# A change to a kernel

A Trainium2 kernel in raw Bass. Each change is traced through the code before it is run; then its result is given, and at the end why.

## The inputs

From the reference program:

~~~python
D_MODEL = 1024
BATCH = 1
SEQ = 256
DEPTH = 2
CHUNK = 64
PLE_DIM = 256
EPS = 1e-6
N_EVEN = (DEPTH + 1) // 2
N_ODD = DEPTH // 2
MIX_WIDTH = D_MODEL
A_HEADS = 8
A_HEAD_DIM = MIX_WIDTH // 2 // A_HEADS
A_WIDTH = A_HEADS * A_HEAD_DIM
GMLP_BLOCK = 128
B_WIDTH = MIX_WIDTH - A_WIDTH
CONV_W = 3
AB_IN = 2 * A_WIDTH + 3 * B_WIDTH
C_HEAD_DIM = 128
C_HEADS = D_MODEL // C_HEAD_DIM
C_WIDTH = C_HEADS * C_HEAD_DIM
D_FF = ((8 * D_MODEL // 3 + 127) // 128) * 128
N_EXPERTS = 8
TOP_K = 2
E_FF = 7 * D_MODEL // 2
kernel_name = "hybrid_gmlp_shortconv_hgrn2_moe_trunk"
_drawn_inputs = setup_inputs
def setup_inputs(seed: int = 0) -> dict:
    key = jax.random.key(seed)
    ks = iter(jax.random.split(key, 32))
    f32 = jnp.float32
    def nrm(shape, scale):
        return jax.random.normal(next(ks), shape, f32) * scale
    return {
        "x": nrm((BATCH, SEQ, D_MODEL), 1.0),
        "p": nrm((DEPTH, BATCH, SEQ, PLE_DIM), 1.0),
        "norm_g": 1.0 + nrm((DEPTH, 4, D_MODEL), 0.1),
        "w_in_ab": nrm((N_EVEN, D_MODEL, AB_IN), D_MODEL ** -0.5),
        "a_ln_g": 1.0 + nrm((N_EVEN, A_WIDTH), 0.1),
        "a_ln_b": nrm((N_EVEN, A_WIDTH), 0.1),
        "a_ws": nrm((N_EVEN, A_HEADS, GMLP_BLOCK, GMLP_BLOCK), GMLP_BLOCK ** -0.5),
        "a_bs": 1.0 + nrm((N_EVEN, A_HEADS, GMLP_BLOCK), 0.1),
        "b_conv": nrm((N_EVEN, CONV_W, B_WIDTH), CONV_W ** -0.5),
        "w_out_ab": nrm((N_EVEN, MIX_WIDTH, D_MODEL), MIX_WIDTH ** -0.5),
        "ffn_w_gu": nrm((N_EVEN, D_MODEL, 2 * D_FF), D_MODEL ** -0.5),
        "ffn_w_down": nrm((N_EVEN, D_FF, D_MODEL), D_FF ** -0.5),
        "w_in_c": nrm((N_ODD, D_MODEL, 4 * C_WIDTH), D_MODEL ** -0.5),
        "lb_param": nrm((DEPTH, C_WIDTH), 0.5),
        "c_onorm_g": 1.0 + nrm((N_ODD, C_WIDTH), 0.1),
        "w_out_c": nrm((N_ODD, C_WIDTH, D_MODEL), C_WIDTH ** -0.5),
        "w_router": nrm((N_ODD, D_MODEL, N_EXPERTS), D_MODEL ** -0.5),
        "b_router": nrm((N_ODD, N_EXPERTS), 0.01),
        "e_w_gu": nrm((N_ODD, N_EXPERTS, D_MODEL, 2 * E_FF), D_MODEL ** -0.5),
        "e_w_down": nrm((N_ODD, N_EXPERTS, E_FF, D_MODEL), E_FF ** -0.5),
        "ple_w_proj": nrm((DEPTH, PLE_DIM, D_MODEL), PLE_DIM ** -0.5),
        "ple_w_gate": nrm((DEPTH, D_MODEL, D_MODEL), D_MODEL ** -0.5),
    }
def setup_inputs(seed=0):
    import zlib
    import numpy as np
    out = dict(_drawn_inputs(seed))
    spreads = {}
    factors = {}
    for name, (base, spread) in spreads.items():
        noise = np.random.default_rng([zlib.crc32(name.encode()), seed]).standard_normal(out[name].shape)
        drawn = base * np.exp(spread * noise) if base else spread * noise
        out[name] = __import__('jax').numpy.asarray(drawn.astype(out[name].dtype))
    for name, factor in factors.items():
        out[name] = (out[name] * factor).astype(out[name].dtype)
    return out
~~~

## The kernel

This version passes the check below. Parts that the changes do not touch are left out, as marked.

~~~python
from contextlib import ExitStack
import concourse.bass as bass
from concourse import mybir
ALU = mybir.AluOpType
ACT = mybir.ActivationFunctionType
AXX = mybir.AxisListType.X
F32 = mybir.dt.float32
F32R = mybir.dt.float32r
BF16 = mybir.dt.bfloat16
I32 = mybir.dt.int32
U8 = mybir.dt.uint8
P = 128
RING = 6
RAW = 3
GW = 2048
HW = GW // 2
N = 512
EPS = 1e-6
V_N00, V_N02, V_N10, V_N12, V_LB0, V_LB1, V_ABS, V_CONV, V_ROWS = 0, 8, 16, 24, 32, 40, 48, 56, 68
def trunk(nc, x_d, p_d, norm_g, w_in_ab, a_ln_g, a_ln_b, a_ws, a_bs, b_conv, w_out_ab, ffn_w_gu,
          ffn_w_down, w_in_c, lb_param, c_onorm_g, w_out_c, w_router, b_router, e_w_gu, e_w_down,
          ple_w_proj, ple_w_gate, out_d):
    _, SEQ, D = x_d.shape
    T = SEQ // P
    KT = D // P
    HK = KT // 2
    FF = ffn_w_down.shape[1]
    FB = FF // 256
    E = e_w_down.shape[1]
    EF = e_w_down.shape[2]
    EU = EF // N
    ITEM = 6 * EU
    XTRA = T * P * 2 // (P + 1)
    ITEMS = E + XTRA
    HEADS, HD = 8, 128
    AH, AD = a_ws.shape[1], a_ln_g.shape[1] // a_ws.shape[1]
    AW = AH * AD
    G_AB = 0
    G_OUT = G_AB + 2 * 5
    G_FFN = G_OUT + 4
    G_PLE0 = G_FFN + 3 * FB
    G_INC = G_PLE0 + 5
    G_OUTC = G_INC + 16
    G_MOE = G_OUTC + 4
    assert G_MOE % RING == 0 and ITEM % RING == 0 and G_MOE % RAW == 0
    with ExitStack() as ctx:
        def sb(name, shape, dt=F32):
            return ctx.enter_context(nc.sbuf_tensor(name, shape, dt))
        def sem(name):
            return ctx.enter_context(nc.semaphore(name))
        raw = sb("raw", [P, RAW, GW])
        w_hi = sb("w_hi", [P, RING, GW], F32R)
        w_lo = sb("w_lo", [P, RING, GW], F32R)
        x = sb("x", [P, T, D])
        xn = sb("xn", [P, T, D])
        xT_hi = sb("xT_hi", [P, KT, SEQ], F32R)
        xT_lo = sb("xT_lo", [P, KT, SEQ], F32R)
        gain = sb("gain", [P, D])
        hT_hi = sb("hT_hi", [P, N], F32R)
        hT_lo = sb("hT_lo", [P, N], F32R)
        SC = sb("SC", [P, 9 * 1024 + 8])
        ident = sb("ident", [P, P])
        ones = sb("ones", [P, P])
        before = sb("before", [P, P])
# ... lines 65 to 67 left out
        junk = sb("junk", [P, T * D], BF16)
        vcol = sb("vcol", [P, V_ROWS])
# ... lines 70 to 72 left out
        ss = sb("ss", [P, 8])
        nr = sb("nr", [P, 3, 16])
        lbc = sb("lbc", [P, 4, HEADS])
        rt = sb("rt", [P, 384])
# ... lines 77 to 80 left out
        PS = ctx.enter_context(nc.psum_tensor("PS", [P, 8, N], F32))
        def area(k, n=1):
            return SC[:, 1024 * k:1024 * (k + n)]
# ... lines 84 to 95 left out
        conv = area(6).rearrange("p (k s) -> p k s", k=HK)
# ... lines 97 to 102 stand in the diff
        pgate = area(6, 2)
# ... lines 104 to 112 left out
        oo = area(0, 2).rearrange("p (t n) -> p t n", t=T)
        osq = area(2, 2)
        gg = xn
# ... lines 116 to 137 stand in the diff
        gate_act = sem("gate_act")
        f_evac, q_evac, i_evac, g_evac = (
            sem("f_evac"), sem("q_evac"), sem("i_evac"), sem("g_evac"))
# ... lines 141 to 143 left out
        o_done, o_sq, o_ready = sem("o_done"), sem("o_sq"), sem("o_ready")
# ... lines 145 to 150 left out
        act_step, dve_step, pool_step = sem("act_step"), sem("dve_step"), sem("pool_step")
# ... lines 152 to 154 left out
        def _(sp):
            def load(g, src, turns=0):
                for s in range(2):
                    part = slice(s * HW, (s + 1) * HW)
                    if g >= RAW:
# ... lines 160 to 166 stand in the diff
                    load(g, w_in_ab[2 * c + h])
# ... lines 168 to 233 left out
        def _(pool):
            count = [0]
            def step(ins):
                count[0] += 1
                ins.then_inc(pool_step, 1)
                pool.wait_ge(pool_step, count[0])
# ... lines 240 to 260 left out
            for n, v in enumerate(gains):
# ... lines 262 to 266 left out
                if n == 4:
                    pool.dma_start(pn[:, :, :], p_d[1, 0].rearrange("(t p) n -> p t n", p=P)).then_inc(p_full, 16)
        @block.tensor
        def _(pe):
            def split_matmul(out, a_hi, a_lo, b_hi, b_lo, start, stop):
# ... lines 272 to 295 stand in the diff
            pe.wait_ge(ws_full, 16)
# ... lines 297 to 307 stand in the diff
            for k in range(HK):
# ... lines 309 to 329 left out
            for k in range(HK):
                for t in range(T):
                    c = (k % 2) * SEQ + t * P
                    m = pe.transpose(PS[:, 2 + k // 2, c:c + P], ya[:, t, k * P:(k + 1) * P], ident[:, :])
# ... lines 334 to 343 stand in the diff
            def ffn_gu(g, turns=0):
                half_granule(g, 0, 0, True, False, turns)
                half_granule(g + 1, 0, 1, False, True, turns)
            def ffn_turn(n):
                pe.wait_ge(h_ready, n)
                hv = hh.rearrange("p (t q r) -> p t r q", t=T, r=2)
                for r in range(2):
                    for t in range(T):
# ... lines 352 to 358 stand in the diff
                    for c in range(2):
# ... lines 360 to 380 stand in the diff
                    pe.wait_ge(acc_done, last_item * T + 3 * T)
                for kk in range(2):
                    for t in range(T):
                        c = (kk * T + t) * P
                        m = pe.transpose(PS[:, 3, c:c + P], pn[:, t, kk::2], ident[:, :])
                m.then_inc(pT_psum, 1)
                pe.wait_ge(pT_ready, layer + 1)
                for kk in range(2):
                    pe.wait_ge(lo_done, turns * 2 * RING + (2 * g + kk + 1))
                    for c in range(2):
                        for t in range(T):
                            a = slice((kk * T + t) * P, (kk * T + t + 1) * P)
                            w = slice(kk * D + c * N, kk * D + (c + 1) * N)
# ... lines 394 to 408 stand in the diff
                    pe.wait_ge(*evac)
                half_granule(G_INC + n, c % 2, h, h == 0, h == 1)
# ... lines 411 to 417 left out
            def level(n):
                pe.wait_ge(qk_ready, n + 1)
                for hd in range(HEADS):
                    for t in range(T):
                        tok = slice(t * P, (t + 1) * P)
                        c = (hd % 2) * SEQ + t * P
# ... lines 424 to 431 stand in the diff
            turn_heads(f_nat, fT_psum)
# ... lines 433 to 460 left out
            for t in range(T):
                for hd in range(HEADS):
                    o = PS[:, 2 * t + hd // 4, (hd % 4) * P:(hd % 4 + 1) * P]
                    m = pe.matmul(o, attn[:, hd, t, :], iv[:, t, hd * HD:(hd + 1) * HD], start=True, stop=(t == 0),
                                  skip_group_check=True)
# ... lines 466 to 483 stand in the diff
                                     wr_hi[:, k, :], wr_lo[:, k, :], k == 0, k == KT - 1)
# ... lines 485 to 573 left out
            last_item = pe.value_load(itab[0:1, 0:1], min_val=E - 1, max_val=ITEMS - 1)
# ... lines 575 to 578 left out
            item(last_item, True)
# ... lines 580 to 586 stand in the diff
                for s in range(2):
                    part = slice(s * HW, (s + 1) * HW)
                    if g >= RING:
                        act.wait_ge(used, turns * 2 * RING + (2 * (g - RING) + s + 1))
                    act.wait_ge(raw_full[g % RAW][s], turns * (16 * RING // RAW) + 16 * (g // RAW + 1))
                    act.activation(w_hi[:, g % RING, part], raw[:, g % RAW, part], ACT.Copy).then_inc(hi_done, 1)
            def product(g, turns=0):
                act.wait_ge(used, turns * 2 * RING + 2 * g)
# ... lines 595 to 633 stand in the diff
            product(G_AB + 2)
# ... lines 635 to 642 left out
            act.activation(cT[:, :, 2:SEQ + 2], PS[:, 2:4, :].rearrange("p b (k s) -> p (b k) s", k=2),
                           ACT.Copy).then_inc(cT_ready, 1)
# ... lines 645 to 662 stand in the diff
            def hT(n):
                act.wait_ge(hT_psum, n)
                act.activation(hT_hi[:, :], PS[:, 2, :], ACT.Copy).then_inc(hT_act, 1)
# ... lines 666 to 669 left out
            with act.Fori(0, (FB - 1) // 2) as it:
                for j in range(2):
                    hi(21 + 3 * j, it)
                    hi(22 + 3 * j, it)
                    product(G_FFN + 4 + 3 * j, it)
# ... lines 675 to 701 stand in the diff
            his(59, 61)
            product(G_INC + 4)
            act.activation(f_nat[:, :, N:D], PS[:, 2:4, :], ACT.Copy).then_inc(f_evac, 1)
# ... lines 705 to 727 left out
            act.activation(gg[:, :, 0:N], PS[:, 0:2, :], ACT.Silu).then_inc(g_evac, 1)
            his(70, 72)
# ... lines 730 to 745 stand in the diff
                act.wait_ge(gat_done, n * 2)
                for k in range(KT):
                    m = act.activation(xT_hi[:, k, 0:P], PS[:, 6 + k // 4, (k % 4) * P:(k % 4 + 1) * P], ACT.Copy,
                                       scale=vcol[:, V_N12 + k:V_N12 + k + 1])
# ... lines 750 to 789 left out
            with act.Fori(0, last_item) as i:
# ... lines 791 to 802 stand in the diff
            def step(ins):
                count[0] += 1
                ins.then_inc(dve_step, 1)
                dve.wait_ge(dve_step, count[0])
            def lo(g, turns=0):
                for s in range(2):
                    part = slice(s * HW, (s + 1) * HW)
                    dve.wait_ge(hi_done, turns * 2 * RING + (2 * g + s + 1))
                    dve.tensor_tensor(w_lo[:, g % RING, part], raw[:, g % RAW, part], w_hi[:, g % RING, part].bitcast(F32),
                                      ALU.subtract).then_inc(lo_done, 1)
# ... lines 813 to 869 stand in the diff
            l0, l1 = vcol[:, V_LB0:V_LB0 + 8], vcol[:, V_LB1:V_LB1 + 8]
# ... lines 871 to 873 left out
            dve.sem_inc(exp_ask, 1)
            dve.wait_ge(s_wr, 1)
            dve.tensor_tensor(wr_lo[:, :, :], wr[:, :, :], wr_hi[:, :, :].bitcast(F32), ALU.subtract).then_inc(s_wr, 1)
# ... lines 877 to 884 stand in the diff
            step(dve.tensor_tensor(xr_, ii, ir, ALU.bitwise_xor))
# ... lines 886 to 911 left out
            dve.wait_ge(used, 2 * (G_AB + 6))
            dve.tensor_tensor(xb, PS[:, 4:6, :], xb, ALU.mult).then_inc(c_ready, 1)
# ... lines 914 to 920 stand in the diff
            step(dve.tensor_tensor(vc, vc, lng.unsqueeze(1).broadcast_to([P, T, AW]), ALU.mult))
            dve.tensor_tensor(vc, vc, lnb.unsqueeze(1).broadcast_to([P, T, AW]), ALU.add).then_inc(vn_ready, 1)
# ... lines 923 to 925 left out
            for tap in range(3):
                for k in range(HK):
# ... lines 928 to 931 left out
                    else:
                        m = dve.scalar_tensor_tensor(out=conv[:, k, :], in0=src, scalar=w, in1=conv[:, k, :],
                                                     op0=ALU.mult, op1=ALU.add)
# ... lines 935 to 941 stand in the diff
                cols = slice(h * AD, (h + 1) * AD)
# ... lines 943 to 957 stand in the diff
                dve.tensor_tensor(hh.rearrange("p (t n) -> p t n", t=T), sg.rearrange("p (t n) -> p t n", t=T),
# ... lines 959 to 971 left out
            def pT(n):
# ... lines 973 to 995 stand in the diff
# ... lines 996 to 1035 left out
            dve.sem_inc(qk_ready, 1)
            dve.wait_ge(g_evac, 2)
            dve.wait_ge(gain_full, 48)
# ... lines 1039 to 1058 stand in the diff
            pair = rt[:, 128:128 + E * E].rearrange("p (a b) -> p a b", a=E)
# ... lines 1060 to 1187 left out
            item(last_item, True)
# ... lines 1189 to 1198 stand in the diff
def granules(w, sides=1, columns=512):
# ... lines 1200 to 1228 left out
~~~

## The check

Each version is built for the chip and then run in the instruction-level simulator with its race detector on. The run must end, and the outputs must be finite and agree with the reference within bounds. A version can fail by a data race, a semaphore race, a deadlock, NaN or inf, wrong values, a read of memory that it has not written, or a refusal by the build. The simulator fills memory that was never written with NaN and refuses most reads of bytes that still belong to an earlier tile.

## Change 1, to the kernel above

~~~diff
--- before.py
+++ after.py
@@ -97,6 +97,7 @@
         ybT = area(7).rearrange("p (k s) -> p k s", k=HK)
         uu = xn[:, 0, :].rearrange("p (t n) -> p t n", t=T)
         ya = xn[:, 1, :].rearrange("p (t n) -> p t n", t=T)
+        yg = (area(5).rearrange("p (c n) -> p c n", c=2), area(8).rearrange("p (c n) -> p c n", c=2))
         sg = SC[:, 3 * 1024:3 * 1024 + N]
         hh = SC[:, 3 * 1024 + N:4 * 1024]
         pn = SC[:, 4 * 1024 + 512:5 * 1024].rearrange("p (t n) -> p t n", t=T)
@@ -116,22 +117,25 @@
         acc = area(0, 2).rearrange("p (t n) -> p t n", t=T)
         ye_hi, ye_lo = xT_hi[:, :, P:2 * P], xT_lo[:, :, P:2 * P]
         sel = SC[:, 4 * 1024:4 * 1024 + T * P].rearrange("p (t c) -> p t c", t=T)
+        x_full = [sem(f"x_full{t}") for t in range(T)]
         raw_full = [(sem(f"raw_full{i}a"), sem(f"raw_full{i}b")) for i in range(RAW)]
         hi_done, lo_done, used = sem("hi_done"), sem("lo_done"), sem("used")
         gain_full, gain_free = sem("gain_full"), sem("gain_free")
-        x_full, small_full, ws_full, ln_full, p_full = (
-            sem("x_full"), sem("small_full"), sem("ws_full"), sem("ln_full"), sem("p_full"))
+        small_full, ws_full, ln_full, p_full = (
+            sem("small_full"), sem("ws_full"), sem("ln_full"), sem("p_full"))
         consts, seg_in = sem("consts"), sem("seg_in")
         s_vT, s_vcol, s_wsT, s_wsE, s_wr = sem("vrow_turned"), sem("vcol_ready"), sem("ws_turned"), sem("wsT_ready"), sem("wr_split")
         xT_psum, xT_act, xT_ready = sem("xT_psum"), sem("xT_act"), sem("xT_ready")
         xn_ready = sem("xn_ready")
         ss_ready, rstd_ready = sem("ss_ready"), sem("rstd_ready")
+        y_squared, weighed = sem("y_squared"), sem("weighed")
         x_ready = sem("x_ready")
         v_gelu, vn_ready, xb_ready, c_ready, bg_ready, u_ready = (
             sem("v_gelu"), sem("vn_ready"), sem("xb_ready"), sem("c_ready"), sem("bg_ready"), sem("u_ready"))
         cT_psum, cT_ready, bgT_psum, yb_ready, gm_done, ya_ready = (
             sem("cT_psum"), sem("cT_ready"), sem("bgT_psum"), sem("yb_ready"), sem("gm_done"), sem("ya_ready"))
-        yT_psum, ybT_hi = sem("yT_psum"), sem("ybT_hi")
+        yT_psum, ybT_ready, yb_act, ya_act, yaT_ready = sem("yT_psum"), sem("ybT_ready"), sem("yb_act"), sem("ya_act"), sem("yaT_ready")
+        y_tile0 = sem("y_tile0")
         silu_done, h_ready, cur_step = sem("silu_done"), sem("h_ready"), sem("cur_step")
         hT_psum, hT_act, hT_ready = sem("hT_psum"), sem("hT_act"), sem("hT_ready")
         pT_psum, pT_act, pT_ready = sem("pT_psum"), sem("pT_act"), sem("pT_ready")
@@ -160,7 +164,7 @@
                         sp.wait_ge(lo_done, turns * 2 * RING + (2 * (g - RAW) + s + 1))
                     sp.dma_start(raw[:, g % RAW, part], src[:, part]).then_inc(raw_full[g % RAW][s], 16)
             for t in range(T):
-                sp.dma_start(x[:, t, :], x_d[0, t * P:(t + 1) * P, :]).then_inc(x_full, 16)
+                sp.dma_start(x[:, t, :], x_d[0, t * P:(t + 1) * P, :]).then_inc(x_full[t], 16)
             g = G_AB
             for c in (1, 2, 3, 4, 0):
                 for h in range(2):
@@ -272,24 +276,52 @@
                 pe.matmul(out, a_hi, b_hi, start=start, stop=False, skip_group_check=True)
                 pe.matmul(out, a_lo, b_hi, start=False, stop=False, skip_group_check=True)
                 return pe.matmul(out, a_hi, b_lo, start=False, stop=stop, skip_group_check=True)
+            banks_of = ((0, 1), (2, 3), (4, 5), (6, 7), (4, 6), (5, 7))
+            OUT = 4
+            def part(g, s, t, pair, h, first, last):
+                for j in (2 * s, 2 * s + 1):
+                    r = slice(j * N, (j + 1) * N)
+                    tok = slice(t * P, (t + 1) * P)
+                    m = split_matmul(PS[:, banks_of[pair][t], :], xT_hi[:, HK * h + j, tok], xT_lo[:, HK * h + j, tok],
+                                     w_hi[:, g % RING, r], w_lo[:, g % RING, r],
+                                     first and j == 0, last and j == HK - 1)
+                return m
             def half_granule(g, pair, h, first, last, turns=0):
                 for s in range(2):
                     pe.wait_ge(lo_done, turns * 2 * RING + (2 * g + s + 1))
-                    for t, j in ((t, j) for t in range(T) for j in (2 * s, 2 * s + 1)):
-                        r = slice(j * N, (j + 1) * N)
-                        tok = slice(t * P, (t + 1) * P)
-                        m = split_matmul(PS[:, 2 * pair + t, :], xT_hi[:, HK * h + j, tok], xT_lo[:, HK * h + j, tok],
-                                         w_hi[:, g % RING, r], w_lo[:, g % RING, r],
-                                         first and j == 0, last and j == HK - 1)
+                    for t in range(T):
+                        m = part(g, s, t, pair, h, first, last)
                     m.then_inc(used, 1)
-            def turn_x(src):
-                for b in range(4):
-                    for j in range(2):
-                        kt = 2 * b + j
-                        for t in range(T):
-                            c = (j * T + t) * P
-                            m = pe.transpose(PS[:, 4 + b, c:c + P], src[:, t, kt * P:(kt + 1) * P], ident[:, :])
+            def tile_by_tile(granules, ready, turns=0):
+                for t in range(T):
+                    pe.wait_ge(xT_ready, ready + t + 1)
+                    for g, pair, h, first, last in granules:
+                        for s in range(2):
+                            if t == 0:
+                                pe.wait_ge(lo_done, turns * 2 * RING + (2 * g + s + 1))
+                            m = part(g, s, t, pair, h, first, last)
+                            if t == T - 1:
+                                m.then_inc(used, 1)
+            def last_granule(g, pair, h, turns=0):
+                pe.wait_ge(lo_done, turns * 2 * RING + (2 * g + 2))
+                for t in range(T):
+                    for s in range(2):
+                        m = part(g, s, t, pair, h, False, True)
+                        if t == T - 1:
+                            m.then_inc(used, 1)
+                    if t == 0:
+                        m.then_inc(y_tile0, 1)
+            def turn_x(src, t):
+                for b in range(2):
+                    for j in range(HK):
+                        kt = HK * b + j
+                        m = pe.transpose(PS[:, 4 + 2 * t + b, j * P:(j + 1) * P], src[:, t, kt * P:(kt + 1) * P],
+                                         ident[:, :])
                     m.then_inc(xT_psum, 1)
+            def turn_xn(n):
+                for t in range(T):
+                    pe.wait_ge(xn_ready, T * n + t + 1)
+                    turn_x(xn, t)
             pe.wait_ge(consts, 1)
             pe.wait_ge(small_full, 160)
             pe.transpose(PS[:, 0, 0:V_ROWS], vrow, ident[0:V_ROWS, 0:V_ROWS]).then_inc(s_vT, 1)
@@ -297,11 +329,10 @@
             for h in range(AH):
                 m = pe.transpose(PS[:, 1 + h // 4, (h % 4) * P:(h % 4 + 1) * P], ws[:, h, :], ident[:, :])
             m.then_inc(s_wsT, 1)
-            pe.wait_ge(xn_ready, 1)
-            turn_x(xn)
-            pe.wait_ge(xT_ready, 1)
+            turn_xn(0)
             pe.wait_ge(s_wsE, 1)
-            for n in range(4):
+            tile_by_tile([(G_AB + k, k // 2, k % 2, k % 2 == 0, k % 2 == 1) for k in range(4)], 0)
+            for n in range(2, 4):
                 for h in range(2):
                     half_granule(G_AB + 2 * n + h, n, h, h == 0, h == 1)
             pe.wait_ge(c_ready, 1)
@@ -334,10 +365,10 @@
             m.then_inc(yT_psum, 1)
             pe.wait_ge(yb_ready, 1)
             for c in range(2):
-                half_granule(G_OUT + c, 2 + c, 1, True, False)
-            pe.wait_ge(xT_ready, 2)
-            for c in range(2):
-                half_granule(G_OUT + 2 + c, 2 + c, 0, False, True)
+                half_granule(G_OUT + c, OUT + c, 1, True, False)
+            pe.wait_ge(yaT_ready, 1)
+            half_granule(G_OUT + 2, OUT, 0, False, True)
+            last_granule(G_OUT + 3, OUT + 1, 0)
             def clear(banks):
                 for b in banks:
                     pe.matmul(PS[:, b, :], zeros[:, 0:P], zeros[:, :], start=True, stop=False, skip_group_check=True)
@@ -352,7 +383,7 @@
                         c = (r * T + t) * P
                         m = pe.transpose(PS[:, 2, c:c + P], hv[:, t, r, :], ident[:, :])
                 m.then_inc(hT_psum, 1)
-            def ffn_down(g, n, last, turns=0):
+            def ffn_down(g, n, turns=0):
                 pe.wait_ge(hT_ready, n)
                 for r in range(2):
                     pe.wait_ge(lo_done, turns * 2 * RING + (2 * g + r + 1))
@@ -360,21 +391,33 @@
                         for t in range(T):
                             a = slice((r * T + t) * P, (r * T + t + 1) * P)
                             w = slice(r * D + c * N, r * D + (c + 1) * N)
-                            m = split_matmul(PS[:, 4 + 2 * c + t, :], hT_hi[:, a], hT_lo[:, a],
-                                             w_hi[:, g % RING, w], w_lo[:, g % RING, w], False, last and r == 1)
+                            m = split_matmul(PS[:, 4 + 2 * t + c, :], hT_hi[:, a], hT_lo[:, a],
+                                             w_hi[:, g % RING, w], w_lo[:, g % RING, w], False, False)
                     m.then_inc(used, 1)
-            pe.wait_ge(xn_ready, 2)
-            turn_x(xn)
-            pe.wait_ge(xT_ready, 3)
-            ffn_gu(G_FFN)
+            def ffn_last(g, n):
+                pe.wait_ge(hT_ready, n)
+                pe.wait_ge(lo_done, 2 * g + 2)
+                for t in range(T):
+                    for r in range(2):
+                        for c in range(2):
+                            a = slice((r * T + t) * P, (r * T + t + 1) * P)
+                            w = slice(r * D + c * N, r * D + (c + 1) * N)
+                            m = split_matmul(PS[:, 4 + 2 * t + c, :], hT_hi[:, a], hT_lo[:, a],
+                                             w_hi[:, g % RING, w], w_lo[:, g % RING, w], False, r == 1)
+                        if t == T - 1:
+                            m.then_inc(used, 1)
+                    if t == 0:
+                        m.then_inc(y_tile0, 1)
+            turn_xn(1)
+            tile_by_tile([(G_FFN, 0, 0, True, False), (G_FFN + 1, 0, 1, False, True)], T)
             clear(range(4, 8))
             ffn_turn(1)
             with pe.Fori(0, (FB - 1) // 2) as it:
                 for j in range(2):
                     ffn_gu(G_FFN + 2 + 3 * j, it)
-                    ffn_down(G_FFN + 4 + 3 * j, 2 * it + (j + 1), False, it)
+                    ffn_down(G_FFN + 4 + 3 * j, 2 * it + (j + 1), it)
                     ffn_turn(2 * it + (j + 2))
-            ffn_down(G_PLE0 - 1, FB, True)
+            ffn_last(G_PLE0 - 1, FB)
             def ple(layer, g, turned, turns=0):
                 pe.wait_ge(p_full, 16 * (layer + 1))
                 if layer == 1:
@@ -394,15 +437,14 @@
                             m = split_matmul(PS[:, 2 * c + t, :], hT_hi[:, a], hT_lo[:, a],
                                              w_hi[:, g % RING, w], w_lo[:, g % RING, w], kk == 0, kk == 1)
                     m.then_inc(used, 1)
-                pe.wait_ge(x_ready, turned)
-                turn_x(x)
-                pe.wait_ge(xT_ready, 4 if layer == 0 else 8)
-                for j in range(4):
-                    half_granule(g + 1 + j, 2 + j // 2, j % 2, j % 2 == 0, j % 2 == 1, turns)
-            ple(0, G_PLE0, 2 * T)
-            pe.wait_ge(xn_ready, 3)
-            turn_x(xn)
-            pe.wait_ge(xT_ready, 5)
+                for t in range(T):
+                    pe.wait_ge(x_ready, turned + t + 1)
+                    turn_x(x, t)
+                tile_by_tile([(g + 1 + j, OUT + j // 2, j % 2, j % 2 == 0, j % 2 == 1) for j in range(3)],
+                             (2 if layer == 0 else 6) * T, turns)
+                last_granule(g + 4, OUT + 1, 1, turns)
+            ple(0, G_PLE0, T)
+            turn_xn(2)
             def proj(n, evac=None):
                 c, h = n // 2, n % 2
                 if evac:
@@ -424,8 +466,7 @@
                         m = pe.matmul(PS[:, 4 + hd // 2, c:c + P], kT[:, hd, tok], qT[:, hd, tok],
                                       start=True, stop=True, skip_group_check=True)
                 m.then_inc(at_done, 1)
-            for n in range(4):
-                proj(n)
+            tile_by_tile([(G_INC + n, n // 2, n % 2, n % 2 == 0, n % 2 == 1) for n in range(4)], 3 * T)
             proj(4, (f_evac, 1))
             proj(5)
             pe.wait_ge(f_evac, 2)
@@ -466,18 +507,16 @@
                     if t == 1:
                         m = pe.matmul(o, attx[:, hd, :], iv[:, 0, hd * HD:(hd + 1) * HD], start=False, stop=True,
                                       skip_group_check=True)
-            m.then_inc(o_done, 1)
-            pe.wait_ge(o_ready, 1)
-            turn_x(oo)
-            pe.wait_ge(xT_ready, 6)
-            for c in range(2):
-                for h in range(2):
-                    half_granule(G_OUTC + 2 * c + h, 2 + c, h, h == 0, h == 1)
-            pe.wait_ge(xn_ready, 4)
-            turn_x(xn)
-            pe.wait_ge(xT_ready, 7)
+                m.then_inc(o_done, 1)
+            for t in range(T):
+                pe.wait_ge(o_ready, t + 1)
+                turn_x(oo, t)
+            tile_by_tile([(G_OUTC + n, OUT + n // 2, n % 2, n % 2 == 0, n % 2 == 1) for n in range(3)], 4 * T)
+            last_granule(G_OUTC + 3, OUT + 1, 1)
+            turn_xn(3)
             pe.wait_ge(s_wr, 2)
             for t in range(T):
+                pe.wait_ge(xT_ready, 5 * T + t + 1)
                 for k in range(KT):
                     tok = slice(t * P, (t + 1) * P)
                     m = split_matmul(PS[:, 0, t * E:(t + 1) * E], xT_hi[:, k, tok], xT_lo[:, k, tok],
@@ -580,7 +619,7 @@
             pe.wait_ge(ye_ready, last_item + 2)
             pe.wait_ge(selT_ready, last_item + 2)
             scatter()
-            ple(1, G_MOE, 5 * T, last_item * EU + EU)
+            ple(1, G_MOE, 4 * T, last_item * EU + EU)
         @block.scalar
         def _(act):
             def hi(g, turns=0):
@@ -595,39 +634,52 @@
             def his(a, b):
                 for g in range(a, b):
                     hi(g)
-            def xT(n, v, base):
-                for b in range(4):
-                    act.wait_ge(xT_psum, 4 * base + b + 1)
-                    for j in range(2):
-                        kt = 2 * b + j
-                        src = PS[:, 4 + b, j * SEQ:(j + 1) * SEQ]
-                        m = act.activation(xT_hi[:, kt, :], src, ACT.Copy,
+            def xT(t, n, v):
+                for b in range(2):
+                    act.wait_ge(xT_psum, 2 * T * n + 2 * t + b + 1)
+                    for j in range(HK):
+                        kt, src = HK * b + j, PS[:, 4 + 2 * t + b, j * P:(j + 1) * P]
+                        m = act.activation(xT_hi[:, kt, t * P:(t + 1) * P], src, ACT.Copy,
                                            scale=1.0 if v is None else vcol[:, v + kt:v + kt + 1])
                     m.then_inc(xT_act, 1)
-            def square_y(src):
+            def square_y(k, t, src):
                 for c in range(2):
-                    for t in range(T):
-                        m = act.activation(junk[:, (2 * c + t) * N:(2 * c + t + 1) * N], src(c, t), ACT.Square,
-                                           accum_out=ss[:, 2 * c + t:2 * c + t + 1])
-                m.then_inc(ss_ready, 1)
-            def square_x():
-                for t in range(T):
-                    m = act.activation(junk[:, t * D:(t + 1) * D], x[:, t, :], ACT.Square, accum_out=ss[:, 4 + t:5 + t])
-                m.then_inc(ss_ready, 1)
-            def scale_x(n):
-                act.wait_ge(rstd_ready, n)
-                for t in range(T):
-                    m = act.activation(xn[:, t, :], x[:, t, :], ACT.Copy, scale=nr[:, 1, t:t + 1])
-                m.then_inc(xn_ready, 1)
-            in_psum = lambda c, t: PS[:, 4 + 2 * c + t, :]
-            act.wait_ge(x_full, 16 * T)
-            square_x()
+                    if c == 1:
+                        act.wait_ge(weighed, 2 * T * k + 2 * t + 1)
+                    act.activation(junk[:, t * D + c * N:t * D + (c + 1) * N], src(t)[:, c, :], ACT.Square,
+                                   accum_out=ss[:, 2 * c + t:2 * c + t + 1]).then_inc(y_squared, 1)
+            def square_x(t):
+                act.activation(junk[:, t * D:(t + 1) * D], x[:, t, :], ACT.Square,
+                               accum_out=ss[:, 4 + t:5 + t]).then_inc(ss_ready, 1)
+            def scale_x(t, n):
+                act.wait_ge(rstd_ready, T * n + t + 1)
+                act.activation(xn[:, t, :], x[:, t, :], ACT.Copy, scale=nr[:, 1, t:t + 1]).then_inc(xn_ready, 1)
+            in_psum = lambda t: PS[:, 4 + 2 * t:6 + 2 * t, :]
+            def norms(k, y_n, g, x_n, n, v, turned):
+                act.wait_ge(y_tile0, y_n)
+                square_y(k, 0, in_psum)
+                product(g)
+                square_y(k, 1, in_psum)
+                act.wait_ge(x_ready, x_n + 1)
+                square_x(0)
+                scale_x(0, n)
+                act.wait_ge(x_ready, x_n + 2)
+                square_x(1)
+                xT(0, turned, v)
+                scale_x(1, n)
+                xT(1, turned, v)
+            for t in range(T):
+                act.wait_ge(x_full[t], 16)
+                square_x(t)
             act.wait_ge(small_full, 160)
             act.activation(wr_hi[:, :, :], wr[:, :, :], ACT.Copy).then_inc(s_wr, 1)
-            scale_x(1)
-            his(0, 3)
+            for t in range(T):
+                scale_x(t, 0)
+            his(0, 2)
             act.wait_ge(s_vcol, 1)
-            xT(0, V_N00, 0)
+            xT(0, 0, V_N00)
+            xT(1, 0, V_N00)
+            his(2, 3)
             act.wait_ge(exp_ask, 1)
             act.activation(lbc[:, 0:2, :], lbc[:, 2:4, :], ACT.Exp).then_inc(exp_done, 1)
             his(3, 7)
@@ -645,18 +697,13 @@
             his(12, 14)
             product(G_AB + 10)
             act.activation(uu, PS[:, 0:2, :], ACT.Gelu_apprx_tanh).then_inc(u_ready, 1)
-            act.wait_ge(ybT_hi, 1)
-            act.activation(xT_hi[:, HK:KT, :], ybT, ACT.Copy).then_inc(xT_act, 1)
+            act.wait_ge(ybT_ready, 1)
+            act.activation(xT_hi[:, HK:KT, :], ybT, ACT.Copy).then_inc(yb_act, 1)
             act.wait_ge(yT_psum, 1)
             act.activation(xT_hi[:, 0:HK, :], PS[:, 2:4, :].rearrange("p b (k s) -> p (b k) s", k=2),
-                           ACT.Copy).then_inc(xT_act, 1)
+                           ACT.Copy).then_inc(ya_act, 1)
             his(14, 18)
-            product(G_FFN)
-            square_y(in_psum)
-            act.wait_ge(x_ready, T)
-            square_x()
-            scale_x(3)
-            xT(1, V_N02, 1)
+            norms(0, 1, G_FFN, 0, 1, V_N02, 1)
             his(18, 20)
             def silu():
                 act.activation(sg.rearrange("p (t n) -> p t n", t=T), PS[:, 0:2, 0:256], ACT.Silu).then_inc(silu_done, 1)
@@ -675,27 +722,40 @@
                     silu()
                     hi(23 + 3 * j, it)
                     hT(2 * it + (j + 2))
+            act.wait_ge(y_tile0, 2)
+            square_y(1, 0, in_psum)
             product(G_PLE0)
-            square_y(in_psum)
+            square_y(1, 1, in_psum)
             def pT(n):
                 act.wait_ge(pT_psum, n)
                 act.activation(hT_hi[:, :], PS[:, 3, :], ACT.Copy).then_inc(pT_act, 1)
-            def gate(g, turns=0):
-                for c in range(2):
-                    product(g + 3 + 2 * c, turns)
-                    act.activation(pgate[:, c * 1024:(c + 1) * 1024], PS[:, 4 + 2 * c:6 + 2 * c, :].rearrange("p b n -> p (b n)"),
+            def gate(g, y_n, turns=0):
+                product(g + 3, turns)
+                for t in range(T):
+                    m = act.activation(pgate[:, t * N:(t + 1) * N], PS[:, 4 + 2 * t, :], ACT.Sigmoid)
+                m.then_inc(gate_act, 1)
+                for t in range(T):
+                    if t == 0:
+                        act.wait_ge(y_tile0, y_n)
+                    else:
+                        product(g + 5, turns)
+                    act.activation(pgate[:, 1024 + t * N:1024 + (t + 1) * N], PS[:, 5 + 2 * t, :],
                                    ACT.Sigmoid).then_inc(gate_act, 1)
             pT(1)
             his(51, 52)
-            act.wait_ge(x_ready, 2 * T)
-            xT(2, None, 2)
+            xT(0, 2, None)
+            xT(1, 2, None)
             his(52, 54)
             hi(54)
-            gate(G_PLE0)
+            gate(G_PLE0, 3)
+            act.wait_ge(x_ready, 2 * T + 1)
+            square_x(0)
+            scale_x(0, 2)
             act.wait_ge(x_ready, 3 * T)
-            square_x()
-            scale_x(5)
-            xT(3, V_N10, 3)
+            square_x(1)
+            xT(0, 3, V_N10)
+            scale_x(1, 2)
+            xT(1, 3, V_N10)
             his(55, 59)
             product(G_INC + 2)
             act.activation(f_nat[:, :, 0:N], PS[:, 0:2, :], ACT.Copy).then_inc(f_evac, 1)
@@ -730,16 +790,14 @@
             product(G_INC + 16)
             act.activation(gg[:, :, N:D], PS[:, 2:4, :], ACT.Silu).then_inc(g_evac, 1)
             his(72, 74)
-            act.wait_ge(o_done, 1)
-            act.activation(osq, PS[:, 0:4, :].rearrange("p b n -> p (b n)"), ACT.Square).then_inc(o_sq, 1)
-            xT(4, None, 4)
+            for t in range(T):
+                act.wait_ge(o_done, t + 1)
+                act.activation(osq[:, t * D:(t + 1) * D], PS[:, 2 * t:2 * t + 2, :].rearrange("p b n -> p (b n)"),
+                               ACT.Square).then_inc(o_sq, 1)
+            xT(0, 4, None)
+            xT(1, 4, None)
             his(74, 76)
-            product(G_MOE)
-            square_y(in_psum)
-            act.wait_ge(x_ready, 4 * T)
-            square_x()
-            scale_x(7)
-            xT(5, V_N12, 5)
+            norms(2, 4, G_MOE, 3 * T, 3, V_N12, 5)
             act.wait_ge(lg_max, 1)
             act.activation(rt[:, 2 * E:4 * E], rt[:, 4 * E:6 * E], ACT.Exp).then_inc(lg_exp, 1)
             def xg(n):
@@ -791,12 +849,13 @@
                 item(i, False)
             item(last_item, True)
             output(G_MOE, last_item * EU + EU)
+            pT(2)
             act.wait_ge(acc_done, last_item * T + 3 * T)
-            square_y(lambda c, t: acc[:, t, c * N:(c + 1) * N])
-            pT(2)
-            act.wait_ge(x_ready, 5 * T)
-            xT(7, None, 6)
-            gate(G_MOE, last_item * EU + EU)
+            for t in range(T):
+                square_y(3, t, lambda t: acc[:, t, :].rearrange("p (c n) -> p c n", c=2))
+            xT(0, 6, None)
+            xT(1, 6, None)
+            gate(G_MOE, 5, last_item * EU + EU)
         @block.vector
         def _(dve):
             count = [0]
@@ -813,57 +872,67 @@
             def los(a, b):
                 for g in range(a, b):
                     lo(g)
-            def rsqrt(n):
-                v, y, a = (nr[:, k, 0:n] for k in range(3))
+            def rsqrt(c0, c1):
+                v, y, a = (nr[:, k, c0:c1] for k in range(3))
                 step(dve.tensor_single_scalar(a.bitcast(I32), v.bitcast(I32), 1, op=ALU.logical_shift_right))
                 step(dve.tensor_scalar(y.bitcast(I32), a.bitcast(I32), -1.0, float(0x5F3759DF), ALU.mult, ALU.add))
                 for _ in range(3):
                     step(dve.tensor_tensor(a, y, y, ALU.mult))
                     step(dve.scalar_tensor_tensor(out=a, in0=a, scalar=-0.5, in1=v, op0=ALU.mult, op1=ALU.mult))
                     step(dve.scalar_tensor_tensor(out=y, in0=a, scalar=1.5, in1=y, op0=ALU.add, op1=ALU.mult))
-            def norm_x(n):
-                dve.wait_ge(ss_ready, n)
-                step(dve.tensor_scalar(nr[:, 0, 0:T], ss[:, 4:4 + T], 1.0 / D, EPS, ALU.mult, ALU.add))
-                rsqrt(T)
+            def norm_x(n, t):
+                dve.wait_ge(ss_ready, T * n + t + 1)
+                step(dve.tensor_scalar(nr[:, 0, t:t + 1], ss[:, 4 + t:5 + t], 1.0 / D, EPS, ALU.mult, ALU.add))
+                rsqrt(t, t + 1)
                 dve.sem_inc(rstd_ready, 1)
-            def norm_y(n, gains, src, xr):
-                dve.wait_ge(ss_ready, n)
-                step(dve.tensor_tensor(nr[:, 2, 0:T], ss[:, 0:T], ss[:, T:2 * T], ALU.add))
-                step(dve.tensor_scalar(nr[:, 0, 0:T], nr[:, 2, 0:T], 1.0 / D, EPS, ALU.mult, ALU.add))
-                rsqrt(T)
-                dve.sem_inc(rstd_ready, 1)
+            def weigh_y(k, t, gains, src):
                 dve.wait_ge(gain_full, 16 * gains)
-                for t in range(T):
-                    for c in range(2):
-                        cols = slice(c * N, (c + 1) * N)
-                        y = src(c, t)
-                        tmp = SC[:, 5 * 1024 + c * N:5 * 1024 + (c + 1) * N]
-                        m = dve.scalar_tensor_tensor(out=tmp, in0=y, scalar=nr[:, 1, t:t + 1], in1=gain[:, cols],
-                                                     op0=ALU.mult, op1=ALU.mult)
-                        step(m)
-                        if t == T - 1 and c == 1 and gains < 5:
-                            dve.sem_inc(gain_free, 1)
-                        m = dve.tensor_tensor(x[:, t, cols], x[:, t, cols], tmp, ALU.add)
-                        if c == 0:
-                            step(m)
-                    m.then_inc(x_ready, 1)
-                    dve.wait_ge(x_ready, xr - T + t + 1)
-            def xT(n, v, base):
-                for b in range(4):
-                    dve.wait_ge(xT_act, base + b + 1)
-                    for j in range(2):
-                        kt = 2 * b + j
-                        src = PS[:, 4 + b, j * SEQ:(j + 1) * SEQ]
-                        up = xT_hi[:, kt, :].bitcast(F32)
+                for c in (1, 0):
+                    if c == 0:
+                        dve.wait_ge(y_squared, 2 * T * k + 2 * t + 1)
+                    dve.tensor_tensor(yg[t][:, c, :], src(t)[:, c, :], gain[:, c * N:(c + 1) * N], ALU.mult).then_inc(weighed, 1)
+                dve.wait_ge(weighed, 2 * T * k + 2 * t + 2)
+                if t == T - 1 and gains < 5:
+                    dve.sem_inc(gain_free, 1)
+            def stats_y(k, t):
+                dve.wait_ge(y_squared, 2 * T * k + 2 * t + 2)
+                step(dve.tensor_tensor(nr[:, 2, t:t + 1], ss[:, t:t + 1], ss[:, T + t:T + t + 1], ALU.add))
+                step(dve.tensor_scalar(nr[:, 0, t:t + 1], nr[:, 2, t:t + 1], 1.0 / D, EPS, ALU.mult, ALU.add))
+                rsqrt(t, t + 1)
+            def add_y(t, xr):
+                xt = x[:, t, :].rearrange("p (c n) -> p c n", c=2)
+                dve.scalar_tensor_tensor(out=xt, in0=yg[t], scalar=nr[:, 1, t:t + 1], in1=xt, op0=ALU.mult,
+                                         op1=ALU.add).then_inc(x_ready, 1)
+                dve.wait_ge(x_ready, xr + t + 1)
+            def xT(t, n, v):
+                for b in range(2):
+                    dve.wait_ge(xT_act, 2 * T * n + 2 * t + b + 1)
+                    for j in range(HK):
+                        kt, src = HK * b + j, PS[:, 4 + 2 * t + b, j * P:(j + 1) * P]
+                        dst, up = xT_lo[:, kt, t * P:(t + 1) * P], xT_hi[:, kt, t * P:(t + 1) * P].bitcast(F32)
                         if v is None:
-                            m = dve.tensor_tensor(xT_lo[:, kt, :], src, up, ALU.subtract)
+                            m = dve.tensor_tensor(dst, src, up, ALU.subtract)
                         else:
-                            m = dve.scalar_tensor_tensor(out=xT_lo[:, kt, :], in0=src, scalar=vcol[:, v + kt:v + kt + 1],
+                            m = dve.scalar_tensor_tensor(out=dst, in0=src, scalar=vcol[:, v + kt:v + kt + 1],
                                                          in1=up, op0=ALU.mult, op1=ALU.subtract)
                 m.then_inc(xT_ready, 1)
-            in_psum = lambda c, t: PS[:, 4 + 2 * c + t, :]
+            in_psum = lambda t: PS[:, 4 + 2 * t:6 + 2 * t, :]
+            def norms(k, y_n, g, gains, n, xr, v, turned):
+                dve.wait_ge(y_tile0, y_n)
+                weigh_y(k, 0, gains, in_psum)
+                stats_y(k, 0)
+                add_y(0, xr)
+                dve.wait_ge(used, 2 * g)
+                weigh_y(k, 1, gains, in_psum)
+                norm_x(n, 0)
+                stats_y(k, 1)
+                add_y(1, xr)
+                xT(0, turned, v)
+                norm_x(n, 1)
+                xT(1, turned, v)
             dve.memset(cT[:, :, 0:2], 0.0)
-            norm_x(1)
+            norm_x(0, 0)
+            norm_x(0, 1)
             dve.wait_ge(s_vT, 1)
             step(dve.tensor_copy(vcol[:, :], PS[:, 0, 0:V_ROWS]))
             dve.sem_inc(s_vcol, 1)
@@ -877,8 +946,10 @@
             dve.wait_ge(s_wsT, 1)
             step(dve.tensor_copy(wsT, PS[:, 1:3, :].rearrange("p b (h i) -> p (b h) i", h=4)))
             dve.memset(wsT[64:P, :, 0:64], 0.0).then_inc(s_wsE, 1)
-            los(0, 3)
-            xT(1, V_N00, 0)
+            los(0, 2)
+            xT(0, 0, V_N00)
+            xT(1, 0, V_N00)
+            lo(2)
             dve.wait_ge(seg_in, 2)
             ii, ir, cmp = iota_c[:, :].bitcast(I32), rt[:, 0:P].bitcast(I32), rt[:, P:2 * P]
             xr_ = rt[:, 2 * P:3 * P].bitcast(I32)
@@ -914,7 +985,7 @@
             step(dve.tensor_tensor(qh, ch, ch, ALU.mult))
             step(dve.tensor_reduce(m2, qh, AXX, ALU.add))
             step(dve.tensor_scalar(nr[:, 0, 0:AG], m2, 1.0 / AD, EPS, ALU.mult, ALU.add))
-            rsqrt(AG)
+            rsqrt(0, AG)
             lo(9)
             step(dve.tensor_tensor(ch, ch, nr[:, 1, 0:AG].unsqueeze(2).broadcast_to([P, AG, AD]), ALU.mult))
             dve.wait_ge(ln_full, 32)
@@ -935,7 +1006,7 @@
                 step(m)
             dve.wait_ge(bgT_psum, 1)
             step(dve.tensor_tensor(ybT, conv, PS[:, 4:6, :].rearrange("p b (k s) -> p (b k) s", k=2), ALU.mult))
-            dve.sem_inc(ybT_hi, 1)
+            dve.sem_inc(ybT_ready, 1)
             dve.wait_ge(u_ready, 1)
             for h in range(AH):
                 src = PS[:, 6 + h // 4, (h % 4) * P:(h % 4 + 1) * P].rearrange("p (t d) -> p t d", t=T)
@@ -943,15 +1014,13 @@
                 m = dve.scalar_tensor_tensor(out=ya[:, :, cols], in0=src, scalar=vcol[:, V_ABS + h:V_ABS + h + 1],
                                              in1=uu[:, :, cols], op0=ALU.add, op1=ALU.mult)
             m.then_inc(ya_ready, 1)
-            dve.wait_ge(xT_act, 5)
+            dve.wait_ge(yb_act, 1)
             dve.tensor_tensor(xT_lo[:, HK:KT, :], ybT, xT_hi[:, HK:KT, :].bitcast(F32), ALU.subtract).then_inc(yb_ready, 1)
-            dve.wait_ge(xT_act, 6)
+            dve.wait_ge(ya_act, 1)
             dve.tensor_tensor(xT_lo[:, 0:HK, :], PS[:, 2:4, :].rearrange("p b (k s) -> p (b k) s", k=2),
-                              xT_hi[:, 0:HK, :].bitcast(F32), ALU.subtract).then_inc(xT_ready, 1)
+                              xT_hi[:, 0:HK, :].bitcast(F32), ALU.subtract).then_inc(yaT_ready, 1)
             los(12, 18)
-            norm_y(2, 1, in_psum, T)
-            norm_x(3)
-            xT(3, V_N02, 6)
+            norms(0, 1, G_FFN, 1, 1, 0, V_N02, 1)
             los(18, 21)
             def hidden(n):
                 dve.wait_ge(silu_done, n)
@@ -973,23 +1042,34 @@
                 dve.wait_ge(pT_act, n)
                 dve.tensor_tensor(hT_lo[:, :], PS[:, 3, :], hT_hi[:, :].bitcast(F32), ALU.subtract).then_inc(pT_ready, 1)
             def embed(n, xr):
-                for c in range(2):
-                    dve.wait_ge(gate_act, 2 * n + c + 1)
-                    g = pgate[:, c * 1024:(c + 1) * 1024]
-                    step(dve.tensor_tensor(g, g, PS[:, 2 * c:2 * c + 2, :].rearrange("p b n -> p (b n)"), ALU.mult))
-                    for t in range(T):
-                        cols = slice(c * N, (c + 1) * N)
-                        m = dve.tensor_tensor(x[:, t, cols], x[:, t, cols], g[:, t * N:(t + 1) * N], ALU.add)
-                    m.then_inc(x_ready, 1)
-                dve.wait_ge(x_ready, xr)
-            norm_y(4, 2, in_psum, 2 * T)
+                dve.wait_ge(gate_act, 3 * n + 1)
+                g = pgate[:, 0:1024]
+                step(dve.tensor_tensor(g, g, PS[:, 0:2, :].rearrange("p b n -> p (b n)"), ALU.mult))
+                step(dve.tensor_tensor(x[:, :, 0:N], x[:, :, 0:N], g.rearrange("p (t n) -> p t n", t=T), ALU.add))
+                for t in range(T):
+                    g = pgate[:, 1024 + t * N:1024 + (t + 1) * N]
+                    dve.wait_ge(gate_act, 3 * n + 2 + t)
+                    step(dve.tensor_tensor(g, g, PS[:, 2 + t, :], ALU.mult))
+                    dve.tensor_tensor(x[:, t, N:D], x[:, t, N:D], g, ALU.add).then_inc(x_ready, 1)
+                dve.wait_ge(x_ready, xr + T)
+            dve.wait_ge(y_tile0, 2)
+            weigh_y(1, 0, 2, in_psum)
+            stats_y(1, 0)
+            dve.wait_ge(used, 2 * G_PLE0)
+            weigh_y(1, 1, 2, in_psum)
+            add_y(0, T)
             pT(1)
+            stats_y(1, 1)
+            add_y(1, T)
             los(51, 52)
-            xT(4, None, 10)
+            xT(0, 2, None)
+            xT(1, 2, None)
             los(52, 55)
-            embed(0, 3 * T)
-            norm_x(5)
-            xT(5, V_N10, 14)
+            embed(0, 2 * T)
+            norm_x(2, 0)
+            norm_x(2, 1)
+            xT(0, 3, V_N10)
+            xT(1, 3, V_N10)
             los(55, 62)
             for hd in range(HEADS):
                 dve.wait_ge(fT_act, hd // 2 + 1)
@@ -1039,20 +1119,21 @@
             step(dve.tensor_tensor(gg[:, :, :], gg[:, :, :], gain[:, :].unsqueeze(1).broadcast_to([P, T, D]), ALU.mult))
             dve.sem_inc(gain_free, 1)
             los(72, 74)
-            dve.wait_ge(o_sq, 1)
-            OG = T * HEADS
-            step(dve.tensor_reduce(rt[:, 0:OG], osq.rearrange("p (g n) -> p g n", n=HD), AXX, ALU.add))
-            step(dve.tensor_scalar(nr[:, 0, 0:OG], rt[:, 0:OG], 1.0 / HD, EPS, ALU.mult, ALU.add))
-            rsqrt(OG)
-            step(dve.tensor_tensor(oo.rearrange("p t (h n) -> p (t h) n", n=HD),
-                                   PS[:, 0:4, :].rearrange("p b (h n) -> p (b h) n", n=HD),
-                                   nr[:, 1, 0:OG].unsqueeze(2).broadcast_to([P, OG, HD]), ALU.mult))
-            dve.tensor_tensor(oo, oo, gg[:, :, :], ALU.mult).then_inc(o_ready, 1)
-            xT(6, None, 18)
+            for t in range(T):
+                dve.wait_ge(o_sq, t + 1)
+                heads = slice(t * HEADS, (t + 1) * HEADS)
+                ot = oo[:, t, :].rearrange("p (h n) -> p h n", n=HD)
+                step(dve.tensor_reduce(rt[:, heads], osq[:, t * D:(t + 1) * D].rearrange("p (g n) -> p g n", n=HD), AXX,
+                                       ALU.add))
+                step(dve.tensor_scalar(nr[:, 0, heads], rt[:, heads], 1.0 / HD, EPS, ALU.mult, ALU.add))
+                rsqrt(t * HEADS, (t + 1) * HEADS)
+                step(dve.tensor_tensor(ot, PS[:, 2 * t:2 * t + 2, :].rearrange("p b (h n) -> p (b h) n", n=HD),
+                                       nr[:, 1, heads].unsqueeze(2).broadcast_to([P, HEADS, HD]), ALU.mult))
+                dve.tensor_tensor(oo[:, t, :], oo[:, t, :], gg[:, t, :], ALU.mult).then_inc(o_ready, 1)
+            xT(0, 4, None)
+            xT(1, 4, None)
             los(74, 76)
-            norm_y(6, 4, in_psum, 4 * T)
-            norm_x(7)
-            xT(7, V_N12, 22)
+            norms(2, 4, G_MOE, 4, 3, 3 * T, V_N12, 5)
             chosen, ex, lm, lg = (rt[:, k * T * E:(k + 1) * T * E] for k in range(4))
             mx, rank = rt[:, 64:64 + T], rt[:, 80:80 + T * E]
             later = rt[:, 256:256 + E * E].rearrange("p (a b) -> p a b", a=E)
@@ -1189,10 +1270,14 @@
             output(last_item + 2)
             add_output(last_item + 1, last_item * 2 + 3)
             dve.wait_ge(acc_done, last_item * T + 3 * T)
-            norm_y(8, 5, lambda c, t: acc[:, t, c * N:(c + 1) * N], 5 * T)
             pT(2)
-            xT(8, None, 26)
-            embed(1, 6 * T)
+            for t in range(T):
+                weigh_y(3, t, 5, lambda t: acc[:, t, :].rearrange("p (c n) -> p c n", c=2))
+                stats_y(3, t)
+                add_y(t, 4 * T)
+            xT(0, 6, None)
+            xT(1, 6, None)
+            embed(1, 5 * T)
 _INS = ["x", "p", "norm_g", "w_in_ab", "a_ln_g", "a_ln_b", "a_ws", "a_bs", "b_conv", "w_out_ab", "ffn_w_gu",
         "ffn_w_down", "w_in_c", "lb_param", "c_onorm_g", "w_out_c", "w_router", "b_router", "e_w_gu", "e_w_down",
         "ple_w_proj", "ple_w_gate"]
~~~

### Trace

1. Hunks in order.
- `yg`: `area(5)` for tile 0, `area(8)` for tile 1.
- `x_full` per tile; new semaphores `y_squared`, `weighed`, `y_tile0`, `ybT_ready`, `yb_act`, `ya_act`, `yaT_ready`.
- PE: `banks_of`, `part`, `tile_by_tile`, `last_granule`; `turn_x` writes banks 4+2t+b. OUT pairs are (4,6) and (5,7), so bank 4+2t+c.
- `ffn_down`, `ffn_last`: banks 4+2t+c. `ple`, `G_INC`, `G_OUTC`, router: per-tile waits.
- ACT: per-tile `xT`, `square_y`, `square_x`, `scale_x`, `norms`, `gate`, `osq`.
- DVE: `rsqrt(c0, c1)`, `weigh_y`, `stats_y`, `add_y`, `norms`, `embed`, per-tile head norm, tail.

2. Constants. T=2, D_FF=2816, FB=11, G_OUT=10, G_FFN=14, G_PLE0=47, G_INC=52, G_OUTC=68, G_MOE=72. `area(8)` ends at 9216, inside the 9224 columns of `SC`.

3. Counts.
- `xT_psum`, `xT_act`: 4 per turn, turns 0 to 6, waits 4n+2t+b+1.
- `xT_ready`: 2 per turn; bases 0, T, 2T, 3T, 4T, 5T, 6T belong to turns 0 to 6.
- `ss_ready`, `rstd_ready`, `xn_ready`: 2 each for n=0..3; `stats_y` increments none.
- `x_ready`: 1-2 (norms 0), 3-4, 5-6 (embed 0), 7-8 (norms 2), 9-10 (tail), 11-12.
- `y_tile0`: G_OUT+3 gives 1, `ffn_last` 2, ple 0 gives 3, G_OUTC+3 gives 4, ple 1 gives 5, as waited.
- `used`: still two per granule, in granule order.
All agree.

4. Two increments on one matmul? In `last_granule` and `ffn_last`, `y_tile0` rides on t=0 and `used` on t=1. They are separate instructions.

5. Can `tile_by_tile` starve? At t=0 it needs `lo_done` up to 8 for G_AB while `used` stays 0. `hi(g)` waits on `used` only for g≥6. ACT runs `his(0,2)`, both `xT`, `his(2,3)`, `his(3,7)`; `hi(3)` needs `raw` slot 0, which SP reloads after `lo(0)`. The DVE `lo(3)` call is left out.
G_INC needs granules 52-55: `his(55, 59)` follows `xT(1, 3)`, and `hi(55)` waits `used` ≥ 99, past since `gate` waited 104. `hi(58)` waits `used` ≥ 105, which comes at t=1 after `xT_ready` 8; DVE issues `xT(1, 3)` before `los(55, 62)`, so it arrives.
ple 0 needs 48-50, then 51; `his(51,52)` and `los(51,52)` precede `xT(0,2)`. No cycle shows in the printed lines.

6. ACT and DVE on banks 4-7 in `norms`, k=0, t=0. ACT squares bank 4 (`y_squared` 1) while DVE weighs c=1, bank 5 (`weighed` 1). ACT then waits `weighed` ≥ 1 for bank 5, DVE waits `y_squared` ≥ 1 for bank 4. For t=1 the thresholds are 3 and 3; for k=3, t=1, 15 and 15. The Trainium skill, PSUM — Partial Sum Buffer, states that two engines on one bank and quadrant collide even when both read; each bank here is handed over by a completion count. PE meanwhile writes bank 7 only. The page also states that matmuls complete in program order, so `y_tile0` covers banks 4, 5, 6.

7. Transposes into 4,5 in `turn_xn(1)` wait `xn_ready` 3. That follows `square_x(0)`, `x_ready` 1, `add_y(0)`, which comes after `weighed` ≥ 2 and `y_squared` ≥ 2. Banks 6,7 wait `xn_ready` 4, behind `x_ready` 2 and `stats_y(k,1)`. `xT(0)` overwrites `xT_hi` after a transpose issued behind G_OUT+3, so the matmul reads are complete.

8. ple with OUT banks: tile 0 writes banks 4,5 after `xT_ready` 5, by which ACT and DVE have emptied them; tile 1 writes 6,7 after 6. `gate` reads banks 4,6 after `used` ≥ 100, when tile 1 of granule 49 is done; PE then writes 7, 5, 7. Bank 5 is read after `y_tile0` 3, bank 7 after `used` 104. `clear(range(4, 8))` follows the wait `xT_ready` 4.

9. Is `nr[:, 1, t]` rewritten while `scale_x` reads it? In DVE `norms`, `norm_x(n,0)` fills column 0, and the next calls use column 1 only. `stats_y(k,1)` writes column 1, `add_y(1)` reads it and waits on `x_ready`, then `norm_x(n,1)` rewrites. The head-norm `rsqrt(8,16)` and `rsqrt(0,8)` come long after `xn_ready` 6. Closed.

10. `junk` and `ss`, in the printed lines written by ACT alone. `square_x(t)` overwrites the `junk` range of `square_y(k,t)` after `x_ready`, which follows `y_squared` completion through `stats_y`. `ss[:, 0]` for k+1 is written after `y_tile0`, downstream of `stats_y(k,0)`. In the tail, `square_y(3,t)` waits `acc_done`. The two tiles use separate columns.

11. `add_y` reads `yg[t]` after `dve.wait_ge(weighed, ...+2)`. After the FFN the order is `weigh_y(1,0)`, `stats_y(1,0)`, `weigh_y(1,1)`, `add_y(0,T)`: two buffers, columns apart. The source has one PSUM input, which is legal. `area(8)` is new for this use: which other name lives there is left out (lines 84-95, 104-112, 1060-1187). Its write times are those at which the old code wrote `area(5)`, after the mixer, the FFN, G_OUTC and the MoE. A long-lived tenant of `area(8)` cannot be judged from the printed lines.

12. `embed`: the add on `x[:, :, 0:N]` follows `x_ready` waits of `add_y`. PE's `turn_x(x, t)` read of `x` is complete before granule 49 and `gate_act` 1. In the t loop the t=0 add on `x[:,0,N:D]` has no `step`, but t=1 touches another `g` slice and another row. `square_x(0)` waits `x_ready` 5, the t=0 add, issued after the stepped first half. The final store of `x` is left out; 12 remains the last value.

13. Head norm: `o_done` 1 follows t=0 (banks 0,1). ACT squares 0,1 while PE writes 2,3. DVE reads 0,1 after `o_sq` 1 while ACT reads 2,3. `turn_x(oo,0)` writes banks 4,5 after `o_ready` 1; their last earlier readers produced `attn` and `attx`, consumed by matmuls before `o_done` 2. The wait before this loop is left out.

14. G_OUT first halves now write banks 4,6 and 5,7, the same set 4-7 as before, after `yb_ready`, which DVE raises behind its reads of 4:6 and 6:8. The ACT wait `act.wait_ge(x_ready, 2 * T)` is gone before `xT(0,2)`; `xT_psum` 9 implies `x_ready` 3. In the tail `pT(2)` moved ahead of the `acc_done` wait, but PE raises `pT_psum` 2 only after that same wait.

15. Semaphore races? `weighed`, `y_squared`, `y_tile0` each have a single incrementing engine. `x_full[t]` now has one DMA each, the form the Trainium skill, DMA: Bandwidth & Descriptors, asks for. The initial pair `G_AB` tile 0 writes banks 0 and 2 after `s_wsE`, raised after the `vcol` and `wsT` copies.

16. Weighing. No printed line fails. The riskiest new access is the crossed ACT and DVE reading of banks 4-7, closed by `act.wait_ge(weighed, 2 * T * k + 2 * t + 1)` and `dve.wait_ge(y_squared, 2 * T * k + 2 * t + 1)`. Residual risk lies in the unseen tenant of `area(8)` and the unseen granule order. The forecast is a pass.

Verdict before the run: it passes the check (chance of passing: 66 in 100).

### Result

The version passed the check.

## Why change 1 passed

A near version failed with a data race:

~~~text
PsumBankConflict: PSUM bank conflict (core 0): DVE READ(PS) and the earlier Activation READ(PS) both use PSUM bank 4, partitions 0-31, and nothing orders them: the earlier instruction is Activation instruction #66 and engine DVE is only synchronized with Activation instructions through #65.
Prior Instruction I-3868 : ACT Activation wait:S[y_tile0]>=1 out=[dt.bfloat16@junk_set:[[2048, 128], [1, 512]], dt.float32@ss_set:[[8, 128], [1, 1]]] in=[dt.float32@PS_set+2048:[[4096, 128], [1, 512]], 0, 1, 0] func=ActivationFunctionType.Square 
[cut]
~~~

From that version to this one (the hunks that bear on the fault; 11 others are left out):

~~~diff
--- before.py
+++ after.py
@@ -129,4 +129,5 @@
         xn_ready = sem("xn_ready")
         ss_ready, rstd_ready = sem("ss_ready"), sem("rstd_ready")
+        y_squared, weighed = sem("y_squared"), sem("weighed")
         x_ready = sem("x_ready")
         v_gelu, vn_ready, xb_ready, c_ready, bg_ready, u_ready = (
@@ -642,9 +643,10 @@
                                            scale=1.0 if v is None else vcol[:, v + kt:v + kt + 1])
                     m.then_inc(xT_act, 1)
-            def square_y(t, src):
+            def square_y(k, t, src):
                 for c in range(2):
-                    m = act.activation(junk[:, t * D + c * N:t * D + (c + 1) * N], src(t)[:, c, :], ACT.Square,
-                                       accum_out=ss[:, 2 * c + t:2 * c + t + 1])
-                m.then_inc(ss_ready, 1)
+                    if c == 1:
+                        act.wait_ge(weighed, 2 * T * k + 2 * t + 1)
+                    act.activation(junk[:, t * D + c * N:t * D + (c + 1) * N], src(t)[:, c, :], ACT.Square,
+                                   accum_out=ss[:, 2 * c + t:2 * c + t + 1]).then_inc(y_squared, 1)
             def square_x(t):
                 act.activation(junk[:, t * D:(t + 1) * D], x[:, t, :], ACT.Square,
@@ -883,11 +886,15 @@
                 rsqrt(t, t + 1)
                 dve.sem_inc(rstd_ready, 1)
-            def weigh_y(t, gains, src):
+            def weigh_y(k, t, gains, src):
                 dve.wait_ge(gain_full, 16 * gains)
-                step(dve.tensor_tensor(yg[t], src(t), gain[:, :].rearrange("p (c n) -> p c n", c=2), ALU.mult))
+                for c in (1, 0):
+                    if c == 0:
+                        dve.wait_ge(y_squared, 2 * T * k + 2 * t + 1)
+                    dve.tensor_tensor(yg[t][:, c, :], src(t)[:, c, :], gain[:, c * N:(c + 1) * N], ALU.mult).then_inc(weighed, 1)
+                dve.wait_ge(weighed, 2 * T * k + 2 * t + 2)
                 if t == T - 1 and gains < 5:
                     dve.sem_inc(gain_free, 1)
-            def stats_y(n, t):
-                dve.wait_ge(ss_ready, T * n + t + 1)
+            def stats_y(k, t):
+                dve.wait_ge(y_squared, 2 * T * k + 2 * t + 2)
                 step(dve.tensor_tensor(nr[:, 2, t:t + 1], ss[:, t:t + 1], ss[:, T + t:T + t + 1], ALU.add))
                 step(dve.tensor_scalar(nr[:, 0, t:t + 1], nr[:, 2, t:t + 1], 1.0 / D, EPS, ALU.mult, ALU.add))
@@ -911,16 +918,16 @@
                 m.then_inc(xT_ready, 1)
             in_psum = lambda t: PS[:, 4 + 2 * t:6 + 2 * t, :]
-            def norms(y_n, g, sums, gains, xr, v, turned):
+            def norms(k, y_n, g, gains, n, xr, v, turned):
                 dve.wait_ge(y_tile0, y_n)
-                weigh_y(0, gains, in_psum)
-                stats_y(sums, 0)
+                weigh_y(k, 0, gains, in_psum)
+                stats_y(k, 0)
                 add_y(0, xr)
                 dve.wait_ge(used, 2 * g)
-                weigh_y(1, gains, in_psum)
-                norm_x(sums + 1, 0)
-                stats_y(sums, 1)
+                weigh_y(k, 1, gains, in_psum)
+                norm_x(n, 0)
+                stats_y(k, 1)
                 add_y(1, xr)
                 xT(0, turned, v)
-                norm_x(sums + 1, 1)
+                norm_x(n, 1)
                 xT(1, turned, v)
             dve.memset(cT[:, :, 0:2], 0.0)
~~~

The riskiest place is the first read of the output banks. ACT's `square_y` and DVE's `weigh_y` are both released by `y_tile0`, and both read `PS[:, 4 + 2 * t:6 + 2 * t, :]`.

The rule comes from the Trainium skill, PSUM — Partial Sum Buffer: two engines on one bank and quadrant collide even when both only read. The message applies the same rule.

In the near version `weigh_y` read both banks in one instruction, with only `y_tile0` and `gain_full` ahead of it. The message names I-3868, the Square waiting on `y_tile0` ≥ 1 and reading `PS_set+2048`, which is 4 × 512, bank 4. The DVE instruction is cut off; it is likely that `tensor_tensor`. The original `norm_y` read these banks only after `dve.wait_ge(ss_ready, n)`, raised by the last Square.

The passing version crosses the order. For k=0, t=0, ACT starts on bank 4 and DVE on bank 5 (`for c in (1, 0)`). DVE reaches bank 4 only past `dve.wait_ge(y_squared, 2 * T * k + 2 * t + 1)`, value 1. ACT reaches bank 5 only past the matching `weighed` wait, value 1. Each first increment needs nothing from the other engine, so no cycle forms. A run on the chip is not run.

The trace in hindsight. Step 6 decided it: it traced the crossed reads of banks 4 and 5 and the thresholds 1, 3 and 15, the lines whose absence made the near version fail.

Four steps, among others, rested on left-out lines: step 5 (the `lo(3)` call), step 11 (any other tenant of `area(8)`), step 12 (the final store of `x`) and step 13 (the wait before the head-output loop). The pass settles all four for the simulator's check: no deadlock, no reported race and correct values.

To carry over. When a change lets ACT and DVE start reading the same matmul output on one PE semaphore, list the PSUM bank of each read and check that a completion count from one engine precedes the other's read of that bank. Two reads of one bank and quadrant by two engines, with nothing to order them, conflict just as a write and a read do.
